# A change to a kernel

A Trainium2 kernel in Tile for eight cores. Each change is traced through the code before it is run; then its result is given, and at the end why.

## The inputs

From the reference program:

~~~python
D_MODEL = 2048
BATCH = 1
SEQ = 512
DEPTH = 1
ATTN_HEADS = 8
ATTN_QK_DIM = 64
ATTN_V_DIM = 2 * ATTN_QK_DIM
ATTN_QK_WIDTH = ATTN_HEADS * 2 * ATTN_QK_DIM
ATTN_WIDTH = ATTN_HEADS * ATTN_V_DIM
Q_BLOCK = 128
MLSTM_HEADS = 4
MLSTM_QK_DIM = 128
MLSTM_V_DIM = 256
MLSTM_QK_WIDTH = MLSTM_HEADS * MLSTM_QK_DIM
MLSTM_WIDTH = MLSTM_HEADS * MLSTM_V_DIM
CONV_WIDTH = 4
CHUNK = 64
N_MEM = 256
CROSS_HEADS = 4
CROSS_HEAD_DIM = 128
CROSS_WIDTH = CROSS_HEADS * CROSS_HEAD_DIM
D_FF = 4 * D_MODEL
EPS = 1e-6
IN_WIDTHS = (ATTN_QK_WIDTH, ATTN_QK_WIDTH, ATTN_WIDTH, 2 * MLSTM_QK_WIDTH, MLSTM_WIDTH, MLSTM_WIDTH, MLSTM_HEADS, MLSTM_HEADS, D_MODEL, D_MODEL)
IN_WIDTH = sum(IN_WIDTHS)
kernel_name = "hybrid_diffattn_mlstm_gated_block"
_drawn_inputs = setup_float32
def setup_float32(seed: int = 0) -> dict:
    key = jax.random.key(0)
    ks = iter(jax.random.split(key, 40))
    f32 = jnp.float32
    def normal(shape, scale):
        return jax.random.normal(next(ks), shape, f32) * scale
    def gain(shape):
        return 1.0 + normal(shape, 0.02)
    L = DEPTH
    return {
        "x": normal((BATCH, SEQ, D_MODEL), 1.0),
        "mem": normal((BATCH, N_MEM, D_MODEL), 1.0),
        "norm_mix": gain((L, D_MODEL)),
        "w_in": normal((L, D_MODEL, IN_WIDTH), D_MODEL ** -0.5),
        "b_igate": normal((L, MLSTM_HEADS), 0.1),
        "b_fgate": jnp.broadcast_to(jnp.linspace(3.0, 6.0, MLSTM_HEADS, dtype=f32), (L, MLSTM_HEADS)) + normal((L, MLSTM_HEADS), 0.1),
        "conv_w": normal((L, CONV_WIDTH, 2 * MLSTM_QK_WIDTH), CONV_WIDTH ** -0.5),
        "conv_b": normal((L, 2 * MLSTM_QK_WIDTH), 0.02),
        "lam_q1": normal((L, ATTN_QK_DIM), 0.1),
        "lam_k1": normal((L, ATTN_QK_DIM), 0.1),
        "lam_q2": normal((L, ATTN_QK_DIM), 0.1),
        "lam_k2": normal((L, ATTN_QK_DIM), 0.1),
        "attn_norm": gain((L, ATTN_V_DIM)),
        "mlstm_norm": gain((L, MLSTM_WIDTH)),
        "w_attn_br": normal((L, ATTN_WIDTH, D_MODEL), ATTN_WIDTH ** -0.5),
        "w_mlstm_br": normal((L, MLSTM_WIDTH, D_MODEL), MLSTM_WIDTH ** -0.5),
        "w_out": normal((L, D_MODEL, D_MODEL), D_MODEL ** -0.5),
        "norm_cross": gain((L, D_MODEL)),
        "norm_mem": gain((L, D_MODEL)),
        "w_cq": normal((L, D_MODEL, CROSS_WIDTH), D_MODEL ** -0.5),
        "w_ckv": normal((L, D_MODEL, 2 * CROSS_WIDTH), D_MODEL ** -0.5),
        "w_co": normal((L, CROSS_WIDTH, D_MODEL), CROSS_WIDTH ** -0.5),
        "norm_mlp": gain((L, D_MODEL)),
        "w_up": normal((L, D_MODEL, D_FF), D_MODEL ** -0.5),
        "w_down": normal((L, D_FF, D_MODEL), D_FF ** -0.5),
        "norm_final": gain((D_MODEL,)),
    }
def setup_float32(seed=0):
    import zlib
    import numpy as np
    out = dict(_drawn_inputs(seed))
    spreads = {}
    factors = {'norm_mix': 3.127,
     'b_igate': 64.0,
     'conv_b': 8.0,
     'lam_k1': 8.0,
     'lam_q2': 8.0,
     'attn_norm': 7.312,
     'mlstm_norm': 8.0,
     'norm_cross': 8.0,
     'norm_mem': 8.0,
     'norm_mlp': 9.848,
     'norm_final': 7.45}
    for name, (base, spread) in spreads.items():
        noise = np.random.default_rng([zlib.crc32(name.encode()), seed]).standard_normal(out[name].shape)
        drawn = base * np.exp(spread * noise) if base else spread * noise
        out[name] = __import__('jax').numpy.asarray(drawn.astype(out[name].dtype))
    for name, factor in factors.items():
        out[name] = (out[name] * factor).astype(out[name].dtype)
    return out
def setup_inputs():
    return {k: jnp.asarray(v).astype(jnp.bfloat16) for k, v in setup_float32(0).items()}
~~~

## The kernel

This version passes the check below. Parts that the changes do not touch are left out, as marked.

~~~python
from contextlib import ExitStack, contextmanager
import numpy as np
import concourse.bass as bass
import concourse.tile as tile
from concourse import mybir
F = mybir.ActivationFunctionType
A = mybir.AluOpType
AX = mybir.AxisListType
BF = mybir.dt.bfloat16
FH = mybir.dt.float16
F32 = mybir.dt.float32
D, S, NK = 2048, 512, 16
EPS = 1e-6
ALL8 = ("core_a", "core_b", "hbm")
G8 = [list(range(8))]
NEG = -1.0e30
O_AQ, O_AK, O_AV, O_MQK, O_MV, O_MO, O_MI, O_MF, O_GA, O_GM = 0, 1024, 2048, 3072, 4096, 5120, 6144, 6148, 6152, 8200
def input_shard_spec():
    return {
        "conv_w": (None, None, ALL8),
        "conv_b": (None, ALL8),
        "mlstm_norm": (None, ALL8),
        "b_igate": (None, ("core_a", "core_b")),
        "b_fgate": (None, ("core_a", "core_b")),
        "w_attn_br": (None, None, ALL8),
        "w_mlstm_br": (None, None, ALL8),
        "w_out": (None, None, ALL8),
        "w_ckv": (None, None, ALL8),
        "w_co": (None, None, ALL8),
        "w_up": (None, None, ALL8),
        "w_down": (None, None, ALL8),
        "w_cq": (None, ALL8, None),
        "norm_cross": (None, ALL8),
        "norm_mlp": (None, ALL8),
        "norm_final": (ALL8,),
    }
def _tables():
    p = np.arange(128)[:, None]
    c = np.arange(512)[None, :]
    dist = (p + 384 - c).astype(np.float64)
    nb = np.zeros((8, 128, 512), np.float32)
    for h in range(8):
        nb[h] = np.where(dist >= 0, dist * 2.0 ** -(h + 1), -NEG)
    s = np.arange(128)[:, None]
    j = np.arange(128)[None, :]
    mm = np.where(s <= j, 0.0, -NEG).astype(np.float32)
    return nb, mm
def kernel(tc, ins, outs):
    nc = tc.nc
    V, T, SC, P, SY = nc.vector, nc.tensor, nc.scalar, nc.gpsimd, nc.sync
    out = outs[0]
    nbt, mmt = _tables()
    nb_d = nc.inline_tensor(nbt, name="negbias_tab")
    mm_d = nc.inline_tensor(mmt, name="mmask_tab")
    id_d = nc.inline_tensor(np.eye(128, dtype=np.float32), name="ident_tab")
    pid = SY.partition_id()
    vpid = V.partition_id()
    TB = [("xr", 16384, 0, 26), ("wmqk", 4096, 0, 26), ("wv1", 4352, 0, 35), ("waq", 4096, 0, 37), ("wak", 4096, 0, 43), ("wv2", 8192, 0, 58),
          *[(f"fs{i}", 2080, 0, 57) for i in range(4)], ("xT", 16384, 0, 95), ("Rx", 2048, 0, 96), ("negb", 2048, 0, 55),
          ("mmask", 512, 0, 49), ("onesf", 512, 0, 45), ("tri", 512, 0, 40), ("lamv", 512, 0, 40), ("lt", 512, 0, 40), *[(f"cd4{i}", 256, 0, 33) for i in range(4)],
          ("u", 1056, 0, 33), ("mqk", 1024, 0, 39), ("qkA", 8192, 0, 51), ("va", 1024, 0, 62), ("vm1", 1056, 0, 53), ("tho", 1024, 0, 60),
          ("Mx", 2048, 30, 50), *[(f"Md{i}", 512, 30, 50) for i in range(2)], *[(f"pt{i}", 1024, 30, 53) for i in range(4)],
          *[(f"ee{i}", 2048, 30, 52) for i in range(4)], *[(f"pe{i}", 1024, 30, 59) for i in range(4)],
          *[(f"wT{i}", 1024, 30, 62) for i in range(4)], *[(f"dd{i}", 256, 30, 59) for i in range(4)], *[(f"jm{i}", 512, 30, 55) for i in range(2)],
          ("hg", 1024, 40, 65), ("hf", 1024, 40, 61), ("hmT", 1024, 40, 69), ("sqa", 1024, 40, 64), ("attT", 1024, 40, 72), ("attf", 2048, 40, 68),
          ("qT", 1024, 0, 54), ("kT", 1024, 0, 54), ("attA", 8192, 0, 98), ("hmA", 8192, 0, 102),
          ("wga", 8192, 0, 84), ("wgm", 8192, 0, 95), *[(f"tg{i}", 512, 58, 102) for i in range(8)], *[(f"zg{i}", 1024, 58, 96) for i in range(2)],
          ("wab", 4096, 28, 98), ("wmb", 4096, 28, 102), ("wout", 8192, 28, 109), ("wcq", 2048, 28, 111), ("xo", 2048, 28, 80),
          ("memb", 16384, 28, 78), ("wckv", 4096, 28, 78), ("jmm", 2048, 50, 65), ("Rm", 1024, 60, 79), ("ck", 512, 70, 82),
          ("ckA", 4096, 68, 115), ("cv", 2048, 78, 118), ("yA00", 4096, 68, 88), ("yA01", 4096, 68, 91), ("yA10", 4096, 68, 107), ("yA11", 4096, 68, 110),
          ("s1A0", 1024, 68, 95), ("s1A1", 1024, 104, 114), ("cqA0", 2048, 68, 98), ("cqA1", 2048, 104, 116), ("coA0", 2048, 68, 114), ("coA1", 2048, 104, 128),
          *[(f"ya{h}", 2048, 70, 103) for h in range(2)], *[(f"ym{h}{j}", 1024, 70, 103) for h in range(2) for j in range(2)],
          *[(f"yb{h}{j}", 512, 70, 106) for h in range(2) for j in range(2)], ("x1", 4096, 85, 175),
          *[(f"{n}{h}", b, 85, 120) for n, b in (("x1b", 1024), ("sq1", 1024), ("cqS", 2048), ("s1s", 1024), ("s1t", 128), ("cqT", 256), ("cp", 512), ("cpT", 512), ("co", 256), ("cd", 256)) for h in range(2)],
          ("sq2", 2048, 95, 130), *[(f"x2b{h}{j}", 512, 95, 140) for h in range(2) for j in range(2)],
          *[(f"x2A0{j}", 4096, 68, 135) for j in range(2)], *[(f"x2A1{j}", 4096, 104, 160) for j in range(2)],
          ("wup0", 16384, 62, 150), ("wup1", 16384, 66, 160), ("wdn0", 8192, 82, 300), ("wdn1", 8192, 90, 300), ("wdn2", 8192, 100, 300), ("wdn3", 8192, 105, 300),
          *[(f"uA{h}{q}", 8192, (104, 128)[h], 300) for h in range(2) for q in range(4)], *[(f"fA{t}", 4128, 161, 300) for t in range(4)],
          *[(f"rl{i}", 1024, 100, 160) for i in range(2)], *[(f"ub{i}", 1024, 100, 163) for i in range(4)], ("x2t", 4096, 150, 300),
          *[(f"x3{i}", 1024, 161, 300) for i in range(2)], *[(f"pk{i}", 544, 161, 300) for i in range(2)], *[(f"j3{i}", 1024, 161, 300) for i in range(2)],
          *[(f"ob{i}", 4096, 165, 300) for i in range(2)]]
    OFF, placed = {}, []
    for nm, b, t0, t1 in sorted(TB, key=lambda e: (e[1] < 2000, -e[3], -e[1])):
        o = 0
        while True:
            hit = [q for q in placed if q[2] < t1 and t0 < q[3] and q[0] < o + b and o < q[1]]
            if not hit:
                break
            o = max(q[1] for q in hit)
        o = (o + 31) // 32 * 32
        placed.append((o, o + b, t0, t1))
        OFF[nm] = (o, b)
    PLAN_END = max(q[1] for q in placed)
    with ExitStack() as es:
        tpid = T.partition_id()
        cst = es.enter_context(tc.sbuf_pool(name="cst", bufs=1))
        big = es.enter_context(tc.sbuf_pool(name="big", bufs=1))
        pp = es.enter_context(tc.psum_pool(name="pp", bufs=1))
        PB = {"acc": 2, "sp": 2, "ml": 2, "wt": 1, "po": 1}
        cnt = {}
        def pt_(tag, shape=(128, 512), dt=F32):
            return pp.tile(list(shape), dt, name=tag, tag=tag, bufs=PB[tag])
        def acc(shape=(128, 512), dt=F32):
            return pt_("acc", shape, dt)
        def ct(shape, dt=F32, name="c"):
            return cst.tile(list(shape), dt, name=name)
        def sb(name, shape, dt, slot=None):
            return big.tile(list(shape), dt, name=name, offset=OFF[slot or name][0])
        def rot(pre, n, shape, dt):
            i = cnt.get(pre, 0)
            cnt[pre] = i + 1
            return sb(f"{pre}{i % n}", shape, dt)
        def fs():
            return rot("fs", 4, [128, 520], F32)
        def ld(t, src):
            return SY.dma_start(out=t, in_=src)
        w_in = ins["w_in"]
        def wslice(off, width):
            return w_in[0, :, bass.ds(pid * width + off, width)].rearrange("(k p) n -> p k n", p=128)
        def ldk(t, src, n):
            st = t.shape[1] // n
            for q in range(n):
                ld(t[:, q * st:(q + 1) * st, :], src[:, q * st:(q + 1) * st, :])
        xr = sb("xr", [128, 4, D], BF)
        xv = ins["x"][0].rearrange("(t p) f -> p t f", p=128)
        identf = ct([128, 128], F32, "identf")
        g4 = ct([32, 128], BF, "g4")
        ld(identf[:], id_d[:, :])
        SC.dma_start(out=xr[:, :, 0:512], in_=xv[:, :, 0:512])
        for i, nm in enumerate(("norm_mix", "norm_mem")):
            ld(g4[16 * i:16 * i + 16, :], ins[nm][0].rearrange("(k p) -> k p", p=128))
        SC.dma_start(out=xr[:, :, 512:1024], in_=xv[:, :, 512:1024])
        ld(xr[:, :, 1024:1536], xv[:, :, 1024:1536])
        SC.dma_start(out=xr[:, :, 1536:2048], in_=xv[:, :, 1536:2048])
        wmqk = sb("wmqk", [128, NK, 128], BF)
        wv1 = sb("wv1", [128, NK, 136], BF)
        waq = sb("waq", [128, NK, 128], BF)
        wak = sb("wak", [128, NK, 128], BF)
        wv2 = sb("wv2", [128, NK, 256], BF)
        negb = sb("negb", [128, 512], F32)
        cw = ct([128, 4], BF, "cw")
        colsb = ct([128, 4], BF, "colsb")
        gate_b = ct([128, 2], BF, "gate_b")
        lamv = sb("lamv", [128, 4, 64], BF)
        mmask = sb("mmask", [128, 128], F32)
        gmlp_b = ct([128, 4], BF, "gmlp_b")
        gfin = ct([128, 256], BF, "gfin")
        smalls = [(cw[:], ins["conv_w"][0].rearrange("j c -> c j")),
                  (colsb[:, 0:1], ins["conv_b"][0].rearrange("(c o) -> c o", o=1)),
                  (gate_b[:, 0:1], ins["b_igate"][0].partition_broadcast(128)),
                  (gate_b[:, 1:2], ins["b_fgate"][0].partition_broadcast(128)),
                  (mmask[:], mm_d[:, :]),
                  (colsb[:, 1:2], ins["mlstm_norm"][0].rearrange("(c o) -> c o", o=1)),
                  (colsb[:, 2:3], ins["attn_norm"][0].rearrange("(c o) -> c o", o=1)),
                  *[(lamv[:, i, :], ins[nm][0].partition_broadcast(128)) for i, nm in enumerate(("lam_q1", "lam_k1", "lam_q2", "lam_k2"))],
                  (gmlp_b[:, 0:2], ins["norm_mlp"][0].rearrange("(j p) -> p j", p=128)),
                  (gmlp_b[:, 2:4], ins["norm_cross"][0].rearrange("(j p) -> p j", p=128)),
                  (gfin[:], ins["norm_final"][0:256].partition_broadcast(128))]
        def ldi(t, src):
            ld(t, src)
            if smalls:
                ld(*smalls.pop(0))
        for t, off, w0, w1 in ((wmqk, O_MQK, 0, 128), (wv1, O_MV, 0, 128), (wv1, O_MI, 128, 136), (waq, O_AQ, 0, 128), (wak, O_AK, 0, 128)):
            if w0:
                ld(t[:, :, w0:w1], w_in[0, :, off:off + 8].rearrange("(k p) n -> p k n", p=128))
                continue
            for q in range(2):
                ldi(t[:, 8 * q:8 * q + 8, w0:w1], wslice(off, 128)[:, 8 * q:8 * q + 8])
        ld(negb[:], nb_d[bass.ds(pid, 1), :, :].rearrange("o p f -> (o p) f"))
        for q in range(4):
            for c0, off in ((0, O_AV), (128, O_MO)):
                ldi(wv2[:, 4 * q:4 * q + 4, c0:c0 + 128], wslice(off, 128)[:, 4 * q:4 * q + 4])
        wga = sb("wga", [128, NK, 256], BF)
        ldk(wga, wslice(O_GA, 256), 8)
        wgm = sb("wgm", [128, NK, 256], BF)
        ldk(wgm, wslice(O_GM, 256), 8)
        xo = sb("xo", [128, 4, 256], BF)
        ld(xo[:], ins["x"][0, :, bass.ds(pid * 256, 256)].rearrange("(t p) f -> p t f", p=128))
        mbuf = sb("memb", [128, 4, D], BF)
        memr = mbuf[:, 0:2, :]
        memT = mbuf[:, 2:4, :].bitcast(FH).rearrange("p a (b c) -> p (a b) c", c=256)
        mv_ = ins["mem"][0].rearrange("(t p) f -> p t f", p=128)
        for q in range(4):
            ld(memr[:, :, 512 * q:512 * q + 512], mv_[:, :, 512 * q:512 * q + 512])
        wckv = sb("wckv", [128, NK, 128], BF)
        ldk(wckv, ins["w_ckv"][0].rearrange("(k p) n -> p k n", p=128), 4)
        wab = sb("wab", [128, 8, 256], BF)
        ldk(wab, ins["w_attn_br"][0].rearrange("(k p) n -> p k n", p=128), 2)
        wmb = sb("wmb", [128, 8, 256], BF)
        ldk(wmb, ins["w_mlstm_br"][0].rearrange("(k p) n -> p k n", p=128), 2)
        wout = sb("wout", [128, NK, 256], BF)
        ldk(wout, ins["w_out"][0].rearrange("(k p) n -> p k n", p=128), 8)
        wcq = sb("wcq", [128, 2, 512], BF)
        ld(wcq[:], ins["w_cq"][0].rearrange("(k p) n -> p k n", p=128))
        wco = ct([128, 4, 256], BF, "wco")
        ld(wco[:], ins["w_co"][0].rearrange("(k p) n -> p k n", p=128))
        identb = ct([128, 128], BF, "identb")
        V.tensor_copy(identb[:], identf[:])
        identh = ct([128, 128], FH, "identh")
        V.tensor_copy(identh[:], identf[:])
        onesb = ct([128, 128], BF, "onesb")
        V.memset(onesb[:], 1.0)
        onesf = sb("onesf", [128, 128], F32)
        V.memset(onesf[:], 1.0)
        mhalf = ct([128, 8], F32, "mhalf")
        V.memset(mhalf[:], -0.5)
        ET = mybir.EngineType
        start_es = ExitStack()
        start_es.enter_context(tc.manual_schedule(engines={ET.DVE, ET.Activation}))
        def rsq(ss, n, inv, name):
            m = ct([128, n], F32, name + "_m")
            V.tensor_scalar(out=m[:], in0=ss, scalar1=inv, scalar2=EPS, op0=A.mult, op1=A.add)
            r = ct([128, n], F32, name)
            P.tensor_tensor(out=r[:], in0=m[:], in1=mhalf[:, 0:n], op=A.pow)
            return r
        def rsq_g(ss, n, inv, name):
            m = ct([128, n], F32, name + "_m")
            yield DV(n)
            V.tensor_scalar(out=m[:], in0=ss, scalar1=inv, scalar2=EPS, op0=A.mult, op1=A.add)
            r = ct([128, n], F32, name)
            yield PW
            P.tensor_tensor(out=r[:], in0=m[:], in1=mhalf[:, 0:n], op=A.pow)
            return r
# ... lines 224 to 226 left out
        V.tensor_copy(gT[:], gp[:])
        xT = sb("xT", [128, NK, 512], FH)
        ss16 = ct([128, 4, 4], F32, "ss16")
        rots = ["acc", "sp", "ml"]
        warm = ct([128, 1], F32, "warm")
        SC.activation(out=warm[:], in_=mhalf[:, 0:1], func=F.Copy)
        def squares(q):
            for t in range(4):
                src = xr[:, t, q * 512:(q + 1) * 512]
                o = ss16[:, t, q:q + 1]
                j = fs()[:].bitcast(BF)[:, 0:512]
                if t == 0 or (t == 1 and q):
                    SC.activation(out=j, in_=src, func=F.Square, accum_out=o)
                else:
                    V.scalar_tensor_tensor(out=j, in0=src, scalar=1.0, in1=src, op0=A.mult, op1=A.mult, accum_out=o)
        for q in range(4):
            for k in range(4 * q, 4 * q + 4):
# ... lines 244 to 246 left out
                if k % 2 == 0:
                    V.tensor_scalar_mul(out=xT[:, k, :], in0=tp[:], scalar1=gT[:, k:k + 1])
                else:
                    SC.activation(out=xT[:, k, :], in_=tp[:], func=F.Copy, scale=gT[:, k:k + 1])
            if q:
                squares(q - 1)
# ... lines 253 to 258 left out
        def bcast_cols(cols, n, tag):
            pb = pt_(tag, (128, 128 * n))
            for t in range(n):
                T.matmul(pb[:, t * 128:(t + 1) * 128], lhsT=cols[:, t:t + 1].to_broadcast([128, 128]), rhs=identf[:], start=True, stop=True)
            return pb
        Rx = sb("Rx", [128, 512], F32)
        pb = bcast_cols(rx, 4, "wt")
        V.tensor_copy(Rx[:], pb[:])
        cols = ct([128, 4], F32, "cols")
        cwf = ct([128, 4], F32, "cwf")
# ... lines 269 to 281 left out
        class Plan:
            def __init__(self, clock):
                self.free = dict(clock)
                self.ev, self.slots, self.th, self.end, self.lag = {}, {}, [], 0.0, 0.0
            def add(self, prio, gen, ready=0.0):
                t = {"g": gen, "r": ready, "p": prio, "q": None}
                self._next(t)
                self.th.append(t)
            def _next(self, t):
                t["q"] = next(t["g"], None)
            def fork(self, prio, gen):
                self.add(prio, gen, self.end + self.lag)
            def sig(self, key, delay=0.0):
                self.ev[key] = self.end + self.lag + delay
            def rel(self, tag):
                self.slots[tag].append(self.end + self.lag)
            def run_until(self, keys):
                while not keys or not all(k in self.ev for k in keys):
# ... lines 300 to 304 left out
                    c = []
                    for n, t in enumerate(self.th):
                        kind, what = t["q"][:2]
                        if kind == "E":
# ... lines 309 to 331 left out
        S_ = Plan({"PE": 22.0, "DVE": 27.0, "ACT": 25.0, "POOL": 22.0, "DMA": 0.0})
        S_.slots = {"acc": [0.0] * 2, "sp": [0.0] * 2, "ml": [0.0] * 2, "wt": [0.0], "po": [0.0], "pd": [0.0] * 4, "ya": [0.0]}
        S_.ev = {"rx": 27.0, "Rx": 29.0, "x": 22.0}
        sig, rel = S_.sig, S_.rel
        def W(key):
            return ("W", key)
        def Q(tag):
            return ("A", tag)
        def PE(c):
            return ("E", "PE", c)
        def mm(n, cnt=1):
            return PE(cnt * max(0.03, n * 0.000513))
        def DV(n, k=0.00104):
            return ("E", "DVE", 0.07 + n * k)
        def AC(n):
            return ("E", "ACT", 0.1 + n * 0.0009)
        PO, PW = ("E", "POOL", 0.1), ("E", "POOL", 1.0)
        def xsig(key, mb, q=0.35):
            at = max(S_.free["DMA"], S_.end + 0.4)
            S_.free["DMA"] = at + 2.91 * mb
            S_.ev[key] = at + 2.91 * mb + q
        AG = "R p f -> S p R f"
# ... lines 354 to 356 left out
        def exchange(dests):
            with tc.collective(replica_groups=G8, shared_outs=[d[:] for d in dests], sems=len(dests)) as cc:
                for d, s in zip(dests, cc.sems):
                    sem_of[id(d)] = s
                def send(dst, src, pat=AG, kind="repeat"):
                    sm = sem_of[id(dst)]
                    inc = cc.remote_dma_broadcast_einops(dst[:], src, remote_sem=sm, **{kind: pat})
                    cc.wait_inc(sm, inc, acquire=[dst[:]])
                yield send
        def gemm_g(ps, wt, c0, n0=0, n=512):
            for k0 in range(0, NK, 4):
                yield mm(n, 4)
                for k in range(k0, k0 + 4):
                    T.matmul(ps[:], lhsT=wt[:, k, c0:c0 + 128], rhs=xT[:, k, n0:n0 + n], start=(k == 0), stop=(k == NK - 1))
        def gemm_t(ps, wt, t, n):
            for k0 in range(0, NK, 4):
                yield mm(n, 4)
                for k in range(k0, k0 + 4):
                    T.matmul(ps[:], lhsT=xT[:, k, t * 128:(t + 1) * 128], rhs=wt[:, k, :], start=(k == 0), stop=(k == NK - 1))
        def bcast_g(cols, n, pb):
            yield PE(0.27 * n)
            for t in range(n):
                T.matmul(pb[:, t * 128:(t + 1) * 128], lhsT=cols[:, t:t + 1].to_broadcast([128, 128]), rhs=identf[:], start=True, stop=True)
        qkA = sb("qkA", [128, 8, 512], FH)
        attA = sb("attA", [128, 8, 512], FH)
        hmA = sb("hmA", [128, 8, 512], FH)
        ssA = ct([128, 8, 4], F32, "ssA")
        vm1 = sb("vm1", [128, 4, 129], FH)
        gz = ct([128, 4, 8], F32, "gz")
        va = sb("va", [128, 4, 128], FH)
        tho = sb("tho", [128, 4, 128], FH)
        qT = sb("qT", [128, 512], FH)
        kT = sb("kT", [128, 512], FH)
        Mx = sb("Mx", [128, 512], F32)
        acol = ct([128, 4], F32, "acol")
# ... lines 392 to 438 left out
        def conv_g():
# ... lines 440 to 443 left out
            sig("mqk_gemm")
            yield W("Rx")
            yield W("par")
            u = sb("u", [128, 528], FH)
            yield DV(512)
            V.memset(u[:, 0:3], 0.0)
            V.tensor_mul(u[:, 3:515], ps[:], Rx[:])
            rel("acc")
            yield Q("ml")
            pcv = pt_("ml")
            yield mm(512, 4)
            for j in range(4):
                T.matmul(pcv[:], lhsT=cds[j][:], rhs=u[:, j:j + 512], start=(j == 0), stop=(j == 3))
            th = fs()[:].bitcast(FH)[:, 0:512]
            yield AC(512)
            SC.activation(out=th, in_=pcv[:], func=F.Tanh, scale=0.5, bias=hcb[:])
# ... lines 460 to 522 left out
        def v1e_g(t, pv):
            yield W("rx")
            yield DV(60)
            V.tensor_scalar_mul(out=gz[:, t, :], in0=pv[:, 128:136], scalar1=rx[:, t:t + 1])
            sig(f"gz{t}")
            yield AC(160)
            if t == 0:
                P.memset(vm1[:, :, 128:129], 1.0)
            SC.activation(out=vm1[:, t, 0:128], in_=pv[:, 0:128], func=F.Copy, scale=rx[:, t:t + 1])
            rel("sp")
            if t == 3:
                sig("vm1")
# ... lines 535 to 598 left out
        def hm_g():
# ... lines 600 to 622 left out
            yield PO
            snd[0](hmA, hmT[:])
            xsig("hm", 1)
        def aqk_g():
            yield W("mqk_gemm")
            for wt, dst, key in ((waq, qT, "q"), (wak, kT, "k")):
                yield W(f"a{key}go")
                yield Q("acc")
                ps = acc()
                yield from gemm_g(ps, wt, 0)
                S_.fork(0.5, aqke_g(ps, key))
        def aqke_g(ps, key):
            yield W("Rx")
            yield DV(512)
            if key == "q":
                V.scalar_tensor_tensor(out=qT[:], in0=ps[:], scalar=-0.125, in1=Rx[:], op0=A.mult, op1=A.mult)
            else:
                V.tensor_mul(kT[:], ps[:], Rx[:])
            rel("acc")
            sig(key)
        def v2_g():
            yield W("v2go")
            for t in range(4):
                tag = ("acc", "po")[t % 2]
                yield Q(tag)
                pv = pt_(tag, (128, 256))
                yield from gemm_t(pv, wv2, t, 256)
                S_.fork(0.5, v2e_g(t, pv, tag))
                if t == 2:
                    sig("g0go")
        def v2e_g(t, pv, tag):
            yield AC(160)
            SC.activation(out=va[:, t, :], in_=pv[:, 0:128], func=F.Copy, scale=rx[:, t:t + 1])
            yield AC(160)
            SC.activation(out=tho[:, t, :], in_=pv[:, 128:256], func=F.Tanh, scale=rxh[:, t:t + 1])
            rel(tag)
            sig(f"va{t}")
            sig(f"tho{t}")
        aw = {}
        def attS_g(i, m):
# ... lines 663 to 668 left out
                yield PE(n * 0.00075)
                T.matmul(sp[:, 0:n], lhsT=qT[64 * m:64 * m + 64, 128 * i:128 * i + 128], rhs=kT[64 * m:64 * m + 64, 0:n], start=True, stop=True)
                sbt = fs()
                mn = cst.tile([128, 1], F32, name="mn", tag="mn", bufs=4)
                yield DV(n)
                V.tensor_tensor_reduce(out=sbt[:, 0:n], in0=sp[:, 0:n], in1=negb[:, 512 - n:512], scale=1.0, scalar=3.0e38, op0=A.add, op1=A.min, accum_out=mn[:])
                rel("sp")
                pe = rot("pe", 4, [128, 512], FH)
                l = cst.tile([128, 1], F32, name="l", tag="l", bufs=4)
                yield AC(n + 180)
                SC.activation(out=pe[:, 0:n], in_=sbt[:, 0:n], func=F.Exp, scale=-1.0, bias=mn[:], accum_out=l[:])
                ri = cst.tile([128, 1], F32, name="ri", tag="ri", bufs=4)
# ... lines 681 to 691 left out
        def attW_g():
            wTs = {}
            for i in (3, 2, 1, 0):
                n = 128 * (i + 1)
                yield W(f"aw{i}0")
                yield W(f"aw{i}1")
                yield Q("wt")
                wtp = pt_("wt")
                yield mm(128, 2 * i + 2)
                for b in range(i + 1):
                    for m in range(2):
                        T.matmul(wtp[:, b * 128:(b + 1) * 128], lhsT=aw[i, m][0][:, b * 128:(b + 1) * 128], rhs=aw[i, m][1][:], start=(m == 0), stop=(m == 1))
                rel("pd")
                rel("pd")
                wTs[i] = sb(f"wT{i}", [128, 512], FH)
                yield AC(n)
                SC.activation(out=wTs[i][:, 0:n], in_=wtp[:, 0:n], func=F.Copy)
                rel("wt")
            for b in range(4):
                yield W(f"va{b}")
            yield Q("po")
            po = pt_("po")
            yield mm(128, 10)
            for i in range(4):
                for b in range(i + 1):
                    T.matmul(po[:, 128 * i:128 * i + 128], lhsT=va[:, b, :], rhs=wTs[i][:, b * 128:(b + 1) * 128], start=(b == 0), stop=(b == i))
            yield AC(512)
            SC.activation(out=sqa[:], in_=po[:], func=F.Square)
            S_.fork(1, attf_g(po))
            yield Q("sp")
            pss = pt_("sp", (128, 4))
            yield PE(0.1)
            for t in range(4):
                T.matmul(pss[:, t:t + 1], lhsT=sqa[:, 128 * t:128 * t + 128], rhs=onesb[:, 0:1], start=True, stop=True)
            ra = yield from rsq_g(pss[:], 4, 1.0 / 128, "ra")
            rel("sp")
            yield Q("sp")
            pb = pt_("sp")
            yield from bcast_g(ra, 4, pb)
            attT = sb("attT", [128, 512], FH)
            yield W("attf")
            yield DV(560)
            V.scalar_tensor_tensor(out=attT[:], in0=pb[:], scalar=gat[:], in1=attf[:], op0=A.mult, op1=A.mult)
            rel("sp")
            yield PO
            snd[0](attA, attT[:])
            xsig("att", 1)
        def attf_g(po):
            yield DV(512)
            V.tensor_copy(attf[:], po[:])
            rel("po")
            sig("attf")
        mss = ct([128, 2, 2], F32, "mss")
        def memsq_g():
            yield W("memgo")
            for t in range(2):
                for q in range(2):
                    jmm = sb("jmm", [128, 1024], BF)
                    yield AC(1000)
                    SC.activation(out=jmm[:], in_=memr[:, t, 1024 * q:1024 * q + 1024], func=F.Square, accum_out=mss[:, t, q:q + 1])
            ms2 = ct([128, 2], F32, "ms2")
            yield DV(10)
            V.tensor_reduce(out=ms2[:], in_=mss[:], axis=AX.X, op=A.add)
            rmem = yield from rsq_g(ms2[:], 2, 1.0 / D, "rmem")
            yield Q("wt")
            pbm = pt_("wt", (128, 256))
            yield from bcast_g(rmem, 2, pbm)
            Rm = sb("Rm", [128, 256], F32)
            yield DV(256)
            V.tensor_copy(Rm[:], pbm[:])
            rel("wt")
            for k in range(NK):
                yield W(f"mt{k}")
            yield W("ckvgo")
            yield Q("po")
            pc = pt_("po", (128, 256))
            for k0 in range(0, NK, 4):
                yield mm(256, 4)
                for k in range(k0, k0 + 4):
                    T.matmul(pc[:], lhsT=wckv[:, k, :], rhs=memT[:, k, :], start=(k == 0), stop=(k == NK - 1))
            ck = sb("ck", [128, 256], FH)
            yield DV(256)
            V.tensor_mul(ck[:], pc[:], Rm[:])
            rel("po")
            yield W("Cb")
            yield PO
            snd[1](ckA, ck[:])
            xsig("ck", 0.5)
        def memT_g(par):
            yield W("memgo")
            for k in range(par, NK, 2):
                yield Q("ml")
                tp = pt_("ml", (128, 256), BF)
                yield mm(128, 2)
                for t in range(2):
                    T.transpose(tp[:, t * 128:(t + 1) * 128], memr[:, t, k * 128:(k + 1) * 128], identb[:])
                if par:
                    yield DV(190)
                    V.tensor_scalar_mul(out=memT[:, k, :], in0=tp[:], scalar1=gT[:, 16 + k:17 + k])
                else:
                    yield AC(280)
                    SC.activation(out=memT[:, k, :], in_=tp[:], func=F.Copy, scale=gT[:, 16 + k:17 + k])
                rel("ml")
                sig(f"mt{k}")
        wcqh = wcq[:].bitcast(FH)
        def xo_g():
            yield W("xogo")
            for j in range(2):
                yield Q("ml")
                tp = pt_("ml", (128, 512), BF)
                yield mm(128, 4)
                for t in range(4):
                    T.transpose(tp[:, t * 128:(t + 1) * 128], xo[:, t, j * 128:(j + 1) * 128], identb[:])
                yield DV(256)
                V.tensor_copy(xoT[:, j, :], tp[:])
                rel("ml")
            yield W("wcqgo")
            yield W("gmlp")
            for k in range(2):
                yield DV(190)
                V.tensor_scalar_mul(out=wcqh[:, k, :], in0=wcq[:, k, :], scalar1=gmlp[:, 2 + k:3 + k])
            sig("xo")
        cv = [None]
        def cv_g():
            yield W("ck")
            cv[0] = sb("cv", [128, 2, 4, 128], FH)
            for mt in range(2):
                yield Q("ml")
                tp = pt_("ml", (128, 512), FH)
                yield mm(128, 4)
                for g in range(4):
                    T.transpose(tp[:, g * 128:(g + 1) * 128], ckA[:, 4 + g, mt * 128:(mt + 1) * 128], identh[:])
                yield AC(420)
                SC.activation(out=cv[0][:, mt].rearrange("p a b -> p (a b)"), in_=tp[:], func=F.Copy)
                rel("ml")
            sig("cv")
        def gates_g(h):
            yield W(f"g{h}go")
            for gi, wt in enumerate((wga, wgm)):
                for j in range(2):
                    yield Q("acc")
                    ps = acc((128, 256))
                    yield from gemm_g(ps, wt, 128 * j, 256 * h, 256)
                    S_.fork(4, gatee_g(ps, h, gi, j))
            for n in range(4):
                yield W(f"g{h}{n}")
            sig(f"g{h}")
        def gatee_g(ps, h, gi, j):
            zg = rot("zg", 2, [128, 256], F32)
            yield DV(256)
            V.tensor_mul(zg[:], ps[:], Rx[:, 256 * h:256 * h + 256])
            rel("acc")
            tg = sb(f"tg{4 * h + 2 * gi + j}", [128, 256], FH)
            yield AC(256)
            SC.activation(out=tg[:], in_=zg[:], func=F.Tanh, scale=0.5)
            tgs[h, gi, j] = tg
            sig(f"g{h}{2 * gi + j}")
        def y_g(h):
            yield W("hm")
            yield W("Cb")
            hs = slice(256 * h, 256 * h + 256)
            ya = sb(f"ya{h}", [128, 2, 256], F32)
            for wt, src, gi in ((wmb, hmA, 1), (wab, attA, 0)):
                if not gi:
                    yield W("att")
                for j in range(2):
                    yield Q("sp")
                    ps = pt_("sp", (128, 256))
                    for k0 in (0, 4):
                        yield mm(256, 4)
                        for k in range(k0, k0 + 4):
                            T.matmul(ps[:], lhsT=wt[:, k, 128 * j:128 * j + 128], rhs=src[:, k, hs], start=(k == 0), stop=(k == 7))
                    S_.fork(2, ye_g(h, j, gi, ps, ya))
        def ye_g(h, j, gi, ps, ya):
            yield W(f"g{h}{2 * gi + j}")
            if gi:
                yield DV(256)
                V.scalar_tensor_tensor(out=ya[:, j, :], in0=tgs[h, 1, j][:], scalar=1.0, in1=ps[:], op0=A.add, op1=A.mult)
                rel("sp")
            else:
                ym = sb(f"ym{h}{j}", [128, 256], F32)
                yield DV(256)
                V.scalar_tensor_tensor(out=ym[:], in0=tgs[h, 0, j][:], scalar=1.0, in1=ps[:], op0=A.add, op1=A.mult)
                rel("sp")
                yb = sb(f"yb{h}{j}", [128, 256], FH)
                yield DV(256)
                V.tensor_add(yb[:], ym[:], ya[:, j, :])
                yield PO
                snd[1](yA[h, j], yb[:])
                xsig(f"y{h}{j}", 0.5)
        def wout_g(h):
            hs = slice(256 * h, 256 * h + 256)
            yield W(f"y{h}0")
            yield W("xo")
            yield Q("acc")
            yield Q("acc")
            po = [acc((128, 256)), acc((128, 256))]
            for jj in range(2):
                yield W(f"y{h}{jj}")
                for j in range(2):
                    for k0 in (0, 4):
                        yield mm(256, 4)
                        for k in range(k0, k0 + 4):
                            T.matmul(po[j][:], lhsT=wout[:, 2 * k + jj, 128 * j:128 * j + 128], rhs=yA[h, jj][:, k, :], start=(jj == 0 and k == 0), stop=(jj == 1 and k == 7))
            x1b = sb(f"x1b{h}", [128, 2, 256], FH)
            sq1 = sb(f"sq1{h}", [128, 2, 256], BF)
            for j in range(2):
                yield DV(256)
                V.scalar_tensor_tensor(out=x1b[:, j, :], in0=po[j][:], scalar=0.5, in1=xoT[:, j, hs], op0=A.mult, op1=A.add)
            sig(f"x1b{h}")
            aw[h, "x1b"] = x1b
            S_.fork(6, x1_g(h, po))
            for j in range(2):
                yield AC(256)
                SC.activation(out=sq1[:, j, :], in_=x1b[:, j, :], func=F.Square)
            yield Q("ml")
            pss = pt_("ml", (128, 256))
            yield mm(256, 2)
            for j in range(2):
                T.matmul(pss[:], lhsT=onesb[:], rhs=sq1[:, j, :], start=(j == 0), stop=(j == 1))
            s1s = sb(f"s1s{h}", [128, 8, 32], F32)
            yield AC(256)
            SC.activation(out=s1s[:].rearrange("p a b -> p (a b)"), in_=pss[:], func=F.Copy)
            rel("ml")
            if h:
                yield W("Cc")
            yield PO
            snd[1 + h](s1A[h], s1s[:], A2A, "rearrange")
            xsig(f"s1{h}", 0.13)
        def x1_g(h, po):
            hs = slice(256 * h, 256 * h + 256)
            for j in range(2):
                yield DV(256)
                V.scalar_tensor_tensor(out=x1[:, j, hs], in0=po[j][:], scalar=0.5, in1=xoT[:, j, hs], op0=A.mult, op1=A.add)
                rel("acc")
            sig(f"x1{h}")
        def cq_g(h):
            yield W(f"x1b{h}")
            x1b = aw[h, "x1b"]
            cqS = sb(f"cqS{h}", [128, 8, 4, 32], FH)
            for g in range(2):
                yield Q("sp")
                pqs = pt_("sp", (128, 2, 256))
                yield mm(256, 4)
                for a in range(2):
                    for j in range(2):
                        T.matmul(pqs[:, a, :], lhsT=wcqh[:, j, 128 * (2 * g + a):128 * (2 * g + a) + 128], rhs=x1b[:, j, :], start=(j == 0), stop=(j == 1))
                S_.fork(1, cqe0_g(h, cqS, pqs, g))
                S_.fork(1, cqe1_g(h, cqS, pqs, g))
            for g in range(2):
                yield W(f"cqa{h}{g}")
                yield W(f"cqb{h}{g}")
                rel("sp")
            if h:
                yield W("Cc")
            yield PO
            snd[1 + h](cqA[h], cqS[:].rearrange("p s h t -> p s (h t)"), A2A, "rearrange")
            xsig(f"cq{h}", 0.25)
        def cqe0_g(h, cqS, pqs, g):
            yield AC(256)
            SC.activation(out=cqS[:, :, 2 * g, :], in_=pqs[:, 0, :].rearrange("p (s t) -> p s t", s=8), func=F.Copy)
            sig(f"cqa{h}{g}")
        def cqe1_g(h, cqS, pqs, g):
            yield DV(256)
            V.tensor_copy(cqS[:, :, 2 * g + 1, :], pqs[:, 1, :].rearrange("p (s t) -> p s t", s=8))
            sig(f"cqb{h}{g}")
        def rc_g(h):
            yield W(f"s1{h}")
            s1t = sb(f"s1t{h}", [128, 32], F32)
            yield DV(256)
            V.tensor_reduce(out=s1t[:], in_=s1A[h][:].rearrange("p r t -> p t r"), axis=AX.X, op=A.add)
            yield Q("sp")
            psr = pt_("sp", (128, 1))
            yield PE(0.1)
            for d in range(4):
                T.matmul(psr[32 * d:32 * d + 32, :], lhsT=s1t[0:1, :], rhs=identf[0:1, 0:1], start=True, stop=True, skip_group_check=True, tile_position=(0, 32 * d))
            rc = yield from rsq_g(psr[:], 1, 1.0 / D, f"rc{h}")
            rel("sp")
            psc = ct([128, 1], F32, f"psc{h}")
            yield DV(2)
            V.tensor_scalar_mul(out=psc[:], in0=rc[:], scalar1=128.0 ** -0.5)
            aw[h, "psc"] = psc
            sig(f"psc{h}")
        def cross_g(h):
            yield W(f"cq{h}")
            yield Q("ml")
            pq = pt_("ml", (128, 128))
            yield mm(128, 8)
            for r in range(8):
                T.matmul(pq[:], lhsT=identh[:], rhs=cqA[h][:, r, :], start=(r == 0), stop=(r == 7))
            cqT = sb(f"cqT{h}", [128, 128], FH)
            yield DV(128)
            V.tensor_copy(cqT[:], pq[:])
            rel("ml")
            yield W("ck")
            yield Q("wt")
            pcs = pt_("wt", (128, 256))
            yield PE(0.2)
            for g in range(4):
                T.matmul(pcs[32 * g:32 * g + 32, :], lhsT=cqT[:, 32 * g:32 * g + 32], rhs=ckA[:, g, :], start=True, stop=True, skip_group_check=True, tile_position=(0, 32 * g))
            cmx = ct([128, 1], F32, f"cmx{h}")
            cb = ct([128, 1], F32, f"cb{h}")
# ... lines 994 to 998 left out
            V.tensor_scalar_mul(out=cb[:], in0=cmx[:], scalar1=psc[:])
            cp = sb(f"cp{h}", [128, 256], FH)
            cl = ct([128, 1], F32, f"cl{h}")
            yield AC(440)
            SC.activation(out=cp[:], in_=pcs[:], func=F.Exp, scale=psc[:], bias=cb[:], accum_out=cl[:])
            rel("wt")
            cr = ct([128, 1], F32, f"cr{h}")
            cd = sb(f"cd{h}", [128, 128], FH)
            yield DV(200)
            V.reciprocal(cr[:], cl[:])
            V.tensor_scalar_mul(out=cd[:], in0=identh[:], scalar1=cr[:])
            yield Q("po")
            tp = pt_("po", (128, 2, 128))
            yield mm(128, 2)
            for mt in range(2):
                T.matmul(tp[:, mt, :], lhsT=cp[:, mt * 128:(mt + 1) * 128], rhs=cd[:], start=True, stop=True)
            cpT = sb(f"cpT{h}", [128, 2, 128], FH)
            yield DV(256)
            V.tensor_copy(cpT[:], tp[:])
            rel("po")
            yield W("cv")
# ... lines 1020 to 1022 left out
            for g in range(4):
                for mt in range(2):
                    T.matmul(pco[:, g, :], lhsT=cv[0][:, mt, g, :], rhs=cpT[:, mt, 32 * g:32 * g + 32], start=(mt == 0), stop=(mt == 1), skip_group_check=True)
            co = sb(f"co{h}", [128, 128], FH)
            yield DV(128)
            V.tensor_copy(co[:], pco[:].rearrange("p a b -> p (a b)"))
            rel("ml")
            yield PO
            snd[1 + h](coA[h], co[:])
            xsig(f"co{h}", 0.25)
        def wco_g(h):
            hs = slice(256 * h, 256 * h + 256)
            yield W(f"co{h}")
            yield W(f"x1{h}")
            for j in range(2):
# ... lines 1038 to 1077 left out
        def upe_g(ps, ub, h, j):
            rl_ = rot("rl", 2, [128, 256], F32)
            yield DV(256)
            V.tensor_relu(rl_[:], ps[:])
            rel("acc")
            yield AC(256)
            SC.activation(out=ub[:, j % 2, :], in_=rl_[:], func=F.Square)
            if j % 2:
                ubs[h, j // 2] = ub
                sig(f"u{h}{j // 2}")
        def usend_g():
            yield W("Cc")
            for h in range(2):
                for q in range(4):
                    yield W(f"u{h}{q}")
                    if h:
                        yield W("Cd")
                    yield PO
                    snd[2 + h](uA[h, q], ubs[h, q][:].rearrange("p a b -> p (a b)"))
                    xsig(f"uA{h}{q}", 1)
# ... lines 1098 to 1130 left out
        for key, at in (("par1", 20.0), ("par2", 26.0), ("par3", 36.0), ("v1go", 25.5), ("aqgo", 29.0), ("akgo", 32.0), ("v2go", 38.0), ("g1go", 45.5), ("xogo", 56.0), ("memgo", 56.0),
                        ("ckvgo", 52.5), ("wcqgo", 62.5), ("wabgo", 54.0), ("wmbgo", 55.6), ("woutgo", 61.6), ("y1go", 0.0)):
            S_.ev[key] = at
        with exchange([qkA, ssA, attA, hmA]) as send:
            snd[0] = send
            S_.add(0, par_g())
# ... lines 1137 to 1159 left out
        def wl_g(mk, st, src, n, c):
            t = mk()
            for q in range(n):
                yield ("E", "DMA", c)
                yield AC(1)
                at = SC.activation(out=gate[:], in_=mhalf[:, 0:1], func=F.Copy)
                d = ld(t[:, q * st:(q + 1) * st, :], src[:, q * st:(q + 1) * st, :])
                tc.add_manual_dep(d.ins, at.ins.name, dep, reason="paced load")
        def mk_w(lst, i, name, k, n):
            def mk():
                lst[i] = sb(name, [128, k, n], BF)
                return lst[i]
            return mk
        def wls_g():
            for q in range(2):
                yield from wl_g(mk_w(wup, q, f"wup{q}", NK, 512), 1, wuv[:, :, 512 * q:512 * q + 512], NK, 0.37)
                sig(f"wup{q}", 2.0)
            for q in range(4):
                yield W(("y10", "y11", "co0", "x200")[q])
                yield from wl_g(mk_w(wdn, q, f"wdn{q}", 16, 256), 4, wdv[:, 16 * q:16 * q + 16, :], 4, 0.78)
# ... lines 1180 to 1185 left out
        def cross_dests(h):
            s1A[h] = sb(f"s1A{h}", [128, 8, 32], F32)
            cqA[h] = sb(f"cqA{h}", [128, 8, 128], FH)
            coA[h] = sb(f"coA{h}", [128, 8, 128], FH)
            for j in range(2):
                x2A[h, j] = sb(f"x2A{h}{j}", [128, 8, 256], BF)
            return [s1A[h], cqA[h], coA[h], x2A[h, 0], x2A[h, 1]]
        def uA_dests(h):
            return [uA.setdefault((h, q), sb(f"uA{h}{q}", [128, 8, 512], BF)) for q in range(4)]
# ... lines 1195 to 1228 left out
        with exchange(fA) as send:
            for t in range(4):
                ps = pt_("wt" if t % 2 else "po", (128, 256))
                o = 128 * (t % 2)
                for j in range(8):
# ... lines 1234 to 1251 left out
~~~

## The check

Each version is built for the chip and then run in the instruction-level simulator with its race detector on. The run must end, and the outputs must be finite and agree with the reference within bounds. A version can fail by a data race, a semaphore race, a deadlock, NaN or inf, wrong values, a read of memory that it has not written, or a refusal by the build. The simulator fills memory that was never written with NaN and refuses most reads of bytes that still belong to an earlier tile. Tile gives a tile its slot at its first write; tiles of one tag take their slots in the order in which the code first writes them, while other ready work may be reordered; a deadlock over slots is found when the kernel is built.

## Change 1, to the kernel above

~~~diff
--- before.py
+++ after.py
@@ -827,7 +827,7 @@
             sig("cv")
         def gates_g(h):
             yield W(f"g{h}go")
-            for gi, wt in enumerate((wga, wgm)):
+            for gi, wt in ((1, wgm), (0, wga)):
                 for j in range(2):
                     yield Q("acc")
                     ps = acc((128, 256))
@@ -849,6 +849,8 @@
         def y_g(h):
             yield W("hm")
             yield W("Cb")
+            if h:
+                yield W("g1")
             hs = slice(256 * h, 256 * h + 256)
             ya = sb(f"ya{h}", [128, 2, 256], F32)
             for wt, src, gi in ((wmb, hmA, 1), (wab, attA, 0)):
~~~

### Trace

1. The hunks, in order.
 - Hunk 1, `gates_g`: the loop becomes `((1, wgm), (0, wga))`. It touches reads of `wgm`, `wga` and `xT`, PSUM tag `acc`, rotation `zg`, tiles `tg{4 * h + 2 * gi + j}`, and keys `g{h}{2 * gi + j}`.
 - Hunk 2, `y_g`: for h = 1 adds `yield W("g1")` before `ya1` is made and before the first `sp` request.

2. Do index and weight still match? Trip 1, h=0: gi=1, `wgm`, j=0 gives `tg2`, key `g02`, `tgs[0,1,0]`; j=1 gives `tg3`. Then gi=0, `wga` gives `tg0`, `tg1`. For h=1: `tg6`, `tg7`, `tg4`, `tg5`. `ye_g` reads `tgs[h, 1, j]` with the `wmb`/`hmA` sum and `tgs[h, 0, j]` with `wab`/`attA`, after `W(f"g{h}{2 * gi + j}")`. Each pair is unchanged and the names stay distinct, so no value moves.

3. Does every key still arrive? `for n in range(4): yield W(f"g{h}{n}")` covers g10..g13 in any order, then `sig(f"g{h}")` makes `g1`. The name differs from `g1go`, which `S_.ev` presets to 45.5. The new wait names a real event.

4. Can `W("g1")` close a circle in the plan? `gates_g(1)` needs `g1go` and `acc`. `acc` is released by `gatee_g` after one DVE step, by `x1_g` for `wout_g`, and by `conv_g`, `aqke_g`, `v2e_g` and `upe_g`. `wout_g(0)` takes two `acc` slots only after `y00`, and `x1_g(0)` returns them without anything from `y_g(1)`. `gatee_g` needs its `ps`, `zg`, `Rx` and its `tg` tile. None of these waits on y10 or y11. Before the edit, the four `ye_g(1, ...)` already waited for one g1 key each, so y10 and y11 between them depended on all four already. No circle in the printed lines. The lines that add the threads are left out.

5. PSUM: does the swap alter `acc` use? There are still four `acc((128, 256))` tiles per half, each with 16 matmuls from `k == 0` to `k == NK - 1`. Start and stop are intact, and 256 fp32 is 1 KiB, inside one bank. In `y_g(1)` the delay means `sp` is taken later, with its evacuators already able to run, so `sp` is held for less time.

6. `wgm` is read first now. Its load is `ldk(wgm, wslice(O_GA...` no: correction, `ldk(wgm, wslice(O_GM, 256), 8)`, issued after that of `wga`. `wgm` is fully written by eight DMAs before any use in code; Tile orders the matmuls behind them. PE may stall longer, nothing more.

7. The serious question is planned memory: `wga` is declared (0, 84), `wgm` (0, 95), and `wga` now has the last gate reads. Who takes its bytes? Running the placement: wdn0..3 at 0..32768, uA to 98304, x1 at 127104, wup1 at 98304, wup0 at 131200, x2A01 at 147584, sq2 at 151680, yA10 at 153728, yA01 at 157824. `wgm` lands at 118784..126976, `wga` at 161920..170112. Small tiles over `wga` with starts of 84 or later: rl0 at 161920, rl1 at 162944, x2b at 163968, sq10 at 166016, sq11 to 168064, s1s0 and s1s1 to 170112. The earliest writer is `sq1` in `wout_g(0)`.

8. Is the last `wga` read emitted before sq10 is written? sq10 needs y00 and y01, hence the att exchange, `y_g(0)`, the y exchange and the wout matmuls. The declared windows put the `x1b`/`sq1` tiles at 85 or later, and yA00/yA01 readers up to 88 and 91. Gate work is 8 groups of 16 matmuls at about 0.13, near 17 units of PE; `tg` starts at 58 and `g1go` is 45.5. PE load from 22 (projections about 26, the attention, mLSTM and memory parts, and 17 of gates) sums to roughly 75 to 80, and the two exchange gaps before `wout_g(0)` leave PE idle time for the gates. The last `wga` read is then likely near 80, ahead of sq10. The thread priorities and `run_until` lines are left out, so this margin is estimated, not proved. If it failed, sq10 would need bytes of a tile still to be read: deadlock.

9. `wgm` ends earlier, so its successors (x2A10 and x2A11 from 104, `x2t`, `ob`) are safer. `xT` and `Rx` keep the same last readers. `ya1`, `ym1j` and `yb1j` move only if g1 is later than `hm` and `Cb`; they waited on the same gates before.

10. Engines: no new instruction or operand appears; the ops are the same in a new order. The semaphores are Tile's own, and the exchange sends keep their per-destination semaphores.

11. Weighing: values, keys and PSUM close. The riskiest access is the last `wga` matmul of h=1 against sq10 at 166016; `yield W(f"y{h}0")` and the later `W(f"y{h}{jj}")` in `wout_g` hold sq10 back behind two exchanges. The forecast is a pass, with that lifetime as the remaining doubt.

Verdict before the run: it passes the check (chance of passing: 75 in 100).

### Result

The version deadlocked.

~~~text
concourse.bass_interp.DeadlockException: Deadlock detected!
Tile sq10_1300 (needed by I-1309, InstActivation from kernel.py::908) is waiting for a slot of tag 'offset=166016 bytes=1024 bufs=1 align_bytes=32' of pool 'big' (bufs=1); live tiles on the bytes of that tag's free slots: wga_164.
If tiles on the same bytes must be live at the same time, give one of them other bytes, for example with offset= or a larger ring window.
Core 0, ins I-1315, InstActivation from kernel.py::908 deadlocked waiting for instruction I-1309, InstActivation from kernel.py::908 to start in instruction I-1315
Core 0, ins I-1324, InstActivation from kernel.py::954 deadlocked waiting for instruction I-1315, InstActivation from kernel.py::908 to start in instruction I-1324
Core 0, ins I-1330, InstActivation from kernel.py::1167 deadlocked waiting for instruction I-1324, InstActivation from kernel.py::954 to start in instruction I-1330
Core 0, ins I-1331, InstDMACopy from kernel.py::116 deadlocked waiting for instruction I-1330, InstActivation from kernel.py::1167 to complete in instruction I-1331
Core 0, ins I-1333, InstMatmult from kernel.py::913 deadlocked waiting for instruction I-1309, InstActivation from kernel.py::908 to complete in instruction I-1333
Core 0, ins I-1334, InstMatmult from kernel.py::913 deadlocked waiting for instruction I-1315, InstActivation from kernel.py::908 to complete in instruction I-1334
Core 0, ins I-1334, InstMatmult from kernel.py::913 deadlocked waiting for instruction I-1333, InstMatmult from kernel.py::913 to start in instruction I-1334
Core 0, ins I-1336, InstActivation from kernel.py::954 deadlocked waiting for instruction I-1330, InstActivation from kernel.py::1167 to start in instruction I-1336
Core 0, ins I-1337, InstTensorCopy from kernel.py::958 deadlocked waiting for instruction I-1336, InstActivation from kernel.py::954 to complete in instruction I-1337
Core 0, ins I-1338, InstMatmult from kernel.py::370 deadlocked waiting for
~~~

## Trying a fix

Step 8 found this fault and wrongly judged it unlikely: sq10_1300, offset 166016, needs bytes of wga_164, whose last reads hunk 1 moved behind wgm's. The cut message ends at a line-370 matmul. Swapping the two declared ends, 84 and 95, supplies the needed lifetime without disturbing any other placement.

~~~diff
--- before.py
+++ after.py
@@ -65,5 +65,5 @@
           ("hg", 1024, 40, 65), ("hf", 1024, 40, 61), ("hmT", 1024, 40, 69), ("sqa", 1024, 40, 64), ("attT", 1024, 40, 72), ("attf", 2048, 40, 68),
           ("qT", 1024, 0, 54), ("kT", 1024, 0, 54), ("attA", 8192, 0, 98), ("hmA", 8192, 0, 102),
-          ("wga", 8192, 0, 84), ("wgm", 8192, 0, 95), *[(f"tg{i}", 512, 58, 102) for i in range(8)], *[(f"zg{i}", 1024, 58, 96) for i in range(2)],
+          ("wga", 8192, 0, 95), ("wgm", 8192, 0, 84), *[(f"tg{i}", 512, 58, 102) for i in range(8)], *[(f"zg{i}", 1024, 58, 96) for i in range(2)],
           ("wab", 4096, 28, 98), ("wmb", 4096, 28, 102), ("wout", 8192, 28, 109), ("wcq", 2048, 28, 111), ("xo", 2048, 28, 80),
           ("memb", 16384, 28, 78), ("wckv", 4096, 28, 78), ("jmm", 2048, 50, 65), ("Rm", 1024, 60, 79), ("ck", 512, 70, 82),
~~~

Both weights have 8192 bytes and start at 0, and no other 8192-byte entry ends at 84 or 95, so they simply trade places: wga takes 118784, wgm takes 161920, and PLAN_END stays. Bytes under sq10 then belong to the weight read first, as before the change. The risk is that the left-out priorities place even the last wgm read, or y_g(1)'s delayed reads, behind a later tenant. Holding y_g(1) back likely gives the gates more PE room. Chance of passing: 80 in 100.

The patched version deadlocked.

~~~text
concourse.bass_interp.DeadlockException: Deadlock detected!
Tile sq10_1300 (needed by I-1309, InstActivation from kernel.py::908) is waiting for a slot of tag 'offset=166016 bytes=1024 bufs=1 align_bytes=32' of pool 'big' (bufs=1); live tiles on the bytes of that tag's free slots: wgm_173.
If tiles on the same bytes must be live at the same time, give one of them other bytes, for example with offset= or a larger ring window.
Core 0, ins I-1315, InstActivation from kernel.py::908 deadlocked waiting for instruction I-1309, InstActivation from kernel.py::908 to start in instruction I-1315
Core 0, ins I-1324, InstActivation from kernel.py::954 deadlocked waiting for instruction I-1315, InstActivation from kernel.py::908 to start in instruction I-1324
[cut]
~~~

### A second try, on top of the first

The run shows that the first patch fell short: the diagnosis of late gate reads holds, but it counted on wgm's being early enough. The same sq10_1300 at 166016 now finds wgm_173 live, so at least one wgm read also comes after it. The message is cut after I-1324. In `wout_g(0)` the line-908 Square needs these bytes; its `x1b` must first pass only the y exchange and `xo`, neither of which names g1. The second hunk holds only `y_g(1)` for g1; how that and the swapped order moved the half-1 gates likely rests on left-out priorities. A repair must order sq10 after both weights' last reads. `W("g1")` supplies that, placed after `x1_g` is forked, so that `acc` can be returned to the gates; before the fork it could starve them.

~~~diff
--- before.py
+++ after.py
@@ -904,4 +904,5 @@
             aw[h, "x1b"] = x1b
             S_.fork(6, x1_g(h, po))
+            yield W("g1")
             for j in range(2):
                 yield AC(256)
~~~

Key g1 follows the emission of every half-1 gate matmul, so sq10, sq11 and the s1s tiles come after all reads of both weights. gates_g(1) needs only acc, returned by x1_g, and its evacuators, so no circle shows. For h = 1 the wait is already met through y10. The remaining risk is drift: the half-0 cross chain moves later, and a load or exchange buffer in left-out code may claim bytes too early. Chance of passing: 73 in 100.

The patched version passed the check.

The pass confirms that with `W("g1")` before the squares no late gate read meets `sq10`. It was not run on a chip. The patch cures the fault and keeps both hunks. Try 2's "both weights' last reads" asks for too much: after the swap only `wgm` lies under `sq10`, so `g12` and `g13` cover its reads, while `W("g1")` waits for all four gate groups. Try 2's "only the y exchange and `xo`" is false: two `yield Q("acc")` also come first. The wait was never tested without the `TB` swap, and `wgm` keeps the end 84, which its reads did not meet in the first try. Try 1's claim that the swap "supplies the needed lifetime" is false, as its run shows; it rested on left-out priorities.

## Why change 1 failed

The packer in `TB` lets two tiles share bytes when their hand-written windows do not meet, and a slot then waits for the live tile on its bytes. The windows are estimates and order nothing. Before the change, `wga` was read first in each half, and those reads were emitted ahead of `sq10`, which may start at 85. No wait on g1 protected them, only the order that the plan happened to choose.

Reversing the loop gives `wga` the later use. The first message shows both ends: I-1309, the square, waits for `wga`, and I-1338, a line-370 matmul of `gemm_g`, is numbered after it and is stuck too. The first try's run adds a second point: with the ends exchanged, the weight read first is also still live. So the changed plan no longer emits even all of those reads ahead of the squares, and matching the windows to the new loop order is not enough. No run tells which hunk moved them, and the lines by which the plan chooses are left out. Either the last read of the weight under `sq10` must be ordered before the squares, or one of the two tiles needs other bytes.

On a chip. The build stops while the instructions are being ordered, so no program exists and nothing reaches a chip.

The trace in hindsight. Step 7 named the right pair and offset. Step 8 then dismissed it: "The last `wga` read is then likely near 80, ahead of sq10." That is a PE-load sum, taken without asking when the second gate weight was read before. The printed table says so: `wgm`, last until now, ended at 95; `xT`, the gates' moving operand, at 95; `Rx` and `zg`, used by `gatee_g`, at 96. All lie past the 85 where `sq1` may start. The first try's run shows more: even the weight read first was unfinished when `sq10` came.

Step 11 relied on `yield W(f"y{h}0")` to hold `sq10` back. For h=0 those waits depend on the g0 gates through `ye_g(0, ...)`; before the patched version nothing in `wout_g(0)` waited for `g1`. Step 8 admitted the margin was unproved, yet the verdict leaned on it.

Step 4 tested the plan's events for circles, not slots on shared bytes, so its clean result did not cover this deadlock.

Step 9 is wrong that `ya1`, `ym1j` and `yb1j` "waited on the same gates before": the first write of `ya1` waited for `g12` or `g13` alone, each `ym1j` write named only its own gate, and the first two groups of matmuls of `y_g(1)` waited for no half-1 gate. Hunk 2 makes them all wait for all four.

To carry over. When a change reorders the uses of tiles placed by hand-declared lifetimes, give each tile's new last use at least the time of the use it replaces, and compare that with the declared end and with the start of whatever shares its bytes. An added wait can move the other uses too, so those times are only estimates. A dependency chain that holds the later tile back counts only if it passes through the earlier tile's last read.
